# A change to a kernel

A Trainium2 kernel in Tile. Each change is traced through the code before it is run; then its result is given, and at the end why.

## The inputs

From the reference program:

~~~python
D_MODEL = 1024
BATCH = 1
SEQ = 256
DEPTH = 1
DEC_BATCH = 1
DEC_SEQ = 1024
PAST_LEN = 512
GRID_W = 64
MIX_WIDTH = D_MODEL
H_A = 4
DK_A = MIX_WIDTH // 8
DV_A = MIX_WIDTH // 8
H_B = 4
D_HEAD_B = MIX_WIDTH // 16
D_FF = ((8 * D_MODEL // 3 + 127) // 128) * 128
HGRN_CHUNK = 32
Q_BLOCK = 128
ROPE_THETA = 10000.0
N_MOD = 9
EPS = 1e-6
kernel_name = "hymba_hgrn2_diffattn_macaron_dit_step"
_drawn_inputs = setup_inputs
def setup_inputs(seed: int = 0) -> dict:
    key = jax.random.key(seed)
    ks = jax.random.split(key, 24)
    f32 = jnp.float32
    def nrm(k, shape, s=1.0):
        return s * jax.random.normal(k, shape, f32)
    mix_in = 3 * H_A * DK_A + 2 * H_A * DV_A + 3 * H_B * 2 * D_HEAD_B
    mix_out = H_A * DV_A + H_B * 2 * D_HEAD_B
    return {
        "x_prompt": nrm(ks[0], (BATCH, SEQ, D_MODEL)),
        "x_sample": nrm(ks[1], (DEC_BATCH, DEC_SEQ, D_MODEL)),
        "c": nrm(ks[2], (DEC_BATCH, D_MODEL)),
        "cache_attn_k": nrm(ks[3], (DEC_BATCH, DEPTH, PAST_LEN, H_B, 2, D_HEAD_B)),
        "cache_attn_v": nrm(ks[4], (DEC_BATCH, DEPTH, PAST_LEN, H_B, 2 * D_HEAD_B), 0.5),
        "state_hgrn": nrm(ks[5], (DEC_BATCH, DEPTH, 2, H_A, DK_A, DV_A), 0.5),
        "c_ctx": nrm(ks[6], (D_MODEL,)),
        "w_ada": nrm(ks[7], (DEPTH, D_MODEL, N_MOD * D_MODEL), 0.5 * D_MODEL ** -0.5),
        "b_ada": nrm(ks[8], (DEPTH, N_MOD * D_MODEL), 0.02),
        "norm_ffn1": 1.0 + nrm(ks[9], (DEPTH, D_MODEL), 0.05),
        "w_ffn1_in": nrm(ks[10], (DEPTH, D_MODEL, 2 * D_FF), D_MODEL ** -0.5),
        "w_ffn1_out": nrm(ks[11], (DEPTH, D_FF, D_MODEL), D_FF ** -0.5),
        "norm_mix": 1.0 + nrm(ks[12], (DEPTH, D_MODEL), 0.05),
        "w_mix_in": nrm(ks[13], (DEPTH, D_MODEL, mix_in), D_MODEL ** -0.5),
        "w_mix_out": nrm(ks[14], (DEPTH, mix_out, D_MODEL), mix_out ** -0.5),
        "hgrn_lb_logits": nrm(ks[15], (DEPTH + 1, H_A * DK_A), 0.5),
        "hgrn_out_norm": 1.0 + nrm(ks[16], (DEPTH, DV_A), 0.05),
        "attn_q_norm": 1.0 + nrm(ks[17], (DEPTH, D_HEAD_B), 0.05),
        "attn_k_norm": 1.0 + nrm(ks[18], (DEPTH, D_HEAD_B), 0.05),
        "attn_lambda": nrm(ks[19], (DEPTH, 4, D_HEAD_B), 0.1),
        "attn_subln": 1.0 + nrm(ks[20], (DEPTH, 2 * D_HEAD_B), 0.05),
        "norm_ffn2": 1.0 + nrm(ks[21], (DEPTH, D_MODEL), 0.05),
        "w_ffn2_in": nrm(ks[22], (DEPTH, D_MODEL, 2 * D_FF), D_MODEL ** -0.5),
        "w_ffn2_out": nrm(ks[23], (DEPTH, D_FF, D_MODEL), D_FF ** -0.5),
    }
def setup_inputs(seed=0):
    import zlib
    import numpy as np
    out = dict(_drawn_inputs(seed))
    spreads = {}
    factors = {'cache_attn_k': 5.979,
     'cache_attn_v': 4.99,
     'state_hgrn': 8.0,
     'norm_ffn1': 7.363,
     'hgrn_out_norm': 7.363,
     'attn_q_norm': 8.0,
     'attn_lambda': 8.0,
     'attn_subln': 5.978,
     'norm_ffn2': 7.132}
    for name, (base, spread) in spreads.items():
        noise = np.random.default_rng([zlib.crc32(name.encode()), seed]).standard_normal(out[name].shape)
        drawn = base * np.exp(spread * noise) if base else spread * noise
        out[name] = __import__('jax').numpy.asarray(drawn.astype(out[name].dtype))
    for name, factor in factors.items():
        out[name] = (out[name] * factor).astype(out[name].dtype)
    return out
~~~

## The kernel

This version passes the check below. Parts that the changes do not touch are left out, as marked.

~~~python
from collections import deque
from contextlib import ExitStack
import numpy as np
import concourse.bass as bass
import concourse.tile as tile
from concourse import mybir
F32 = mybir.dt.float32
F32R = mybir.dt.float32r
U8 = mybir.dt.uint8
AF = mybir.ActivationFunctionType
ALU = mybir.AluOpType
AX = mybir.AxisListType
PSUM = bass.MemoryType.PSUM
DRAM = bass.MemoryType.DRAM
P = 128
D = 1024
KD = D // P
NS, NP, NC = 1024, 256, 512
NT = NS + NP
TT = NT // P
FF = 2816
NF = FF // P
EPS = 1e-6
LAM_INIT = 0.2
CH = [(0, 512), (512, 512), (1024, 256)]
COND = [0, 0, 1]
FGROUPS = [(f, f + 1) for f in range(0, NF, 2)]
def sub(a, off, dims):
    return bass.AP(tensor=a.tensor, offset=a.offset + off,
                   ap=[list(a.ap[0])] + [list(d) for d in dims])
class Engine:
    def __init__(self, tc, eng):
        self.tc, self.eng, self.pinned = tc, eng, False
    def __getattr__(self, name):
        f = getattr(self.eng, name)
        def call(*a, **k):
            r = f(*a, **k)
            if self.pinned and r is not None:
                self.tc.keep_in_program_order(r)
            return r
        return call
class Engines:
    def __init__(self, tc):
        for n in ("tensor", "vector", "scalar", "gpsimd", "sync"):
            setattr(self, n, Engine(tc, getattr(tc.nc, n)))
    def pin(self, *names):
        for n in ("tensor", "vector", "scalar", "gpsimd", "sync"):
            getattr(self, n).pinned = n in names
class Kern:
    def __init__(self, tc, ins, outs):
        self.tc, self.nc, self.i, self.o = tc, Engines(tc), ins, outs
        self.wq, self.wready, self.side = deque(), deque(), []
        self.h, self.hgen = [None] * 3, [None] * 3
    def pool(self, name, space=None, side=None):
        kw = {} if space is None else {"space": space}
        if space != DRAM:
            kw["reuse_waits"] = "tile"
        if side is not None:
            kw["side"] = side
        return self.tc.tile_pool(name=name, bufs=1, **kw)
    def bank(self, name, cols=512, ps=None):
        pool, bufs = ps or self.ps
        t = pool.tile([P, 512], F32, tag="b", bufs=bufs, name=name)
        return t[:, :cols]
    def wload(self):
        nc = self.nc
        src, name = self.wq.popleft()
        shape = list(src.shape)
        raw = self.wp.tile(shape, F32, tag="wr", bufs=2, name=name + "r")
        nc.sync.dma_start(raw, src)
        hi = self.wp.tile(shape, F32R, tag="wh", bufs=4, name=name + "h")
        nc.scalar.copy(hi, raw)
        lo = self.wp.tile(shape, F32R, tag="wl", bufs=4, name=name + "l")
        nc.gpsimd.tensor_tensor(lo, raw, hi.bitcast(F32), op=ALU.subtract)
        self.wready.append((hi, lo))
    def ahead(self, n):
        while len(self.wready) < n and self.wq:
            self.wload()
    def wpop(self):
        self.ahead(1)
        return self.wready.popleft()
    def wcols(self, w, k0, nk, col, m, name):
        self.wq.append((w[0, k0 * P:(k0 + nk) * P, col:col + m].rearrange("(k p) m -> p k m", p=P), name))
    def tick(self):
        for g in list(self.side):
            if next(g, self) is self:
                self.side.remove(g)
    def finish(self, g):
        if g in self.side:
            for _ in g:
                pass
            self.side.remove(g)
    def finish_all(self):
        while self.side:
            self.tick()
    def mm3(self, out, pairs):
        nc = self.nc
        n = len(pairs)
        for j, (sh, sl, mh, ml) in enumerate(pairs):
            nc.tensor.matmul(out, sh, mh, start=j == 0, stop=False)
            nc.tensor.matmul(out, sh, ml, start=False, stop=False)
            nc.tensor.matmul(out, sl, mh, start=False, stop=j == n - 1)
    def setup(self, cp, tp):
        nc, i = self.nc, self.i
        cc = tp.tile([16, P], F32, tag="cc", bufs=1, name="cc")
        nc.sync.dma_start(cc[0:8, :], i["c"].rearrange("o (r c) -> (o r) c", c=P))
        nc.sync.dma_start(cc[8:16, :], i["c_ctx"].rearrange("(r c) -> r c", c=P))
        self.ident = cp.tile([P, P], F32, name="ident")
        nc.sync.dma_start(self.ident, i["c_ident"])
        self.ones = cp.tile([P, P], F32, name="ones")
        nc.gpsimd.memset(self.ones, 1.0)
        self.nh = cp.tile([P, 8], F32, name="nh")
        nc.gpsimd.memset(self.nh, -0.5)
        vec = tp.tile([104, P], F32, tag="vec", bufs=1, name="vec")
        nc.sync.dma_start(vec[0:72, :], i["b_ada"].rearrange("o (r c) -> (o r) c", c=P))
        for n, k in enumerate(("norm_ffn1", "norm_mix", "norm_ffn2")):
            nc.sync.dma_start(vec[72 + 8 * n:80 + 8 * n, :], i[k].rearrange("o (r c) -> (o r) c", c=P))
        nc.sync.dma_start(vec[96:104, :], i["hgrn_lb_logits"].rearrange("o (r c) -> (o r) c", c=P))
        cs = tp.tile([16, P], F32, tag="cs", bufs=1, name="cs")
        nc.scalar.activation(cs, cc, AF.Silu)
        pc = self.bank("pc", 16)
        nc.tensor.transpose(pc, cs, self.ident[:16, :16])
        self.cst = cp.tile([P, KD, 2, 16], F32, name="cst")
        nc.vector.tensor_copy(
            self.cst, sub(pc, 0, [(1, KD), (8, 2), (0, 16)]))
        pv = self.bank("pv", 104)
        nc.tensor.transpose(pv, vec, self.ident[:104, :104])
        self.vt = cp.tile([P, 104], F32, name="vt")
        nc.vector.tensor_copy(self.vt, pv)
        dl = cp.tile([P, 4], F32, name="dl")
        nc.vector.tensor_tensor(dl, self.vt[:, 96:100], self.vt[:, 100:104], op=ALU.subtract)
        tau = cp.tile([P, 4], F32, name="tau")
        nc.scalar.activation(tau, dl, AF.Tanh, scale=0.5)
        self.c0 = cp.tile([P, 4], F32, name="c0")
        nc.vector.tensor_scalar(self.c0, tau, 0.25, 0.75, op0=ALU.mult, op1=ALU.add)
        self.c1 = cp.tile([P, 4], F32, name="c1")
        nc.vector.tensor_scalar(self.c1, tau, -0.25, 0.25, op0=ALU.mult, op1=ALU.add)
        self.c1n = cp.tile([P, 4], F32, name="c1n")
        nc.vector.tensor_scalar(self.c1n, tau, 0.25, -0.25, op0=ALU.mult, op1=ALU.add)
        self.mt = [cp.tile([P, KD, 2], F32, name=f"mt{j}") for j in range(9)]
        self.sv = {}
        self.cp = cp
    def ada(self, tp, j, bufs):
        nc, i = self.nc, self.i
        ws = []
        def load(k):
            w = tp.tile([P, D], F32, tag="wada", bufs=bufs, name=f"wada{j}_{k}")
            nc.sync.dma_start(w, i["w_ada"][0, k * P:(k + 1) * P, j * D:(j + 1) * D])
            ws.append(w)
        load(0)
        yield
        ps = self.bank(f"ada{j}", 256)
        for k in range(KD):
            if k + 1 < KD:
                load(k + 1)
            for q in range(4):
                nc.tensor.matmul(ps[32 * q:32 * q + 32], self.cst[:, k].rearrange("p a b -> p (a b)"),
                                 ws[k][:, q * 256:(q + 1) * 256], start=k == 0, stop=k == KD - 1,
                                 tile_position=(0, 32 * q))
            yield
        m = tp.tile([P, 256], F32, tag="wada", bufs=bufs, name=f"mada{j}")
        nc.vector.tensor_copy(m, ps)
        yield
        pt = self.bank(f"adat{j}", 256)
        for h in range(2):
            nc.tensor.transpose(pt[:, h * P:(h + 1) * P], m[:, h * P:(h + 1) * P], self.ident)
        nc.vector.tensor_tensor(sub(self.mt[j], 0, [(4, 4), (2, 2), (1, 2)]),
                                sub(pt, 0, [(32, 4), (128, 2), (16, 2)]),
                                sub(self.vt, 8 * j, [(2, 4), (1, 2), (0, 2)]), op=ALU.add)
        if j in (1, 4, 7):
            s = self.cp.tile([P, KD, 2], F32, name=f"sv{j}")
            g = sub(self.vt, 72 + 8 * (j // 3), [(1, KD), (0, 2)])
            nc.vector.scalar_tensor_tensor(s, self.mt[j], 1.0, g, op0=ALU.add, op1=ALU.mult)
            self.sv[j // 3] = s
        if j in (2, 8):
            nc.vector.tensor_scalar(self.mt[j], self.mt[j], 0.5, None, op0=ALU.mult)
    def ada_block(self, tp, hp, b):
        nc, i = self.nc, self.i
        w = hp.tile([P, 2, KD, 256], F32, tag=("hl1", "hh1")[b % 2], name=f"wadb{b}")
        for j in range(2):
            nc.sync.dma_start(w[:, j], i["w_ada"][0, :, j * D + b * 256:j * D + (b + 1) * 256]
                              .rearrange("(k p) m -> p k m", p=P))
        yield
        ps = self.bank(f"adb{b}", P)
        for k in range(KD):
            for q in range(4):
                nc.tensor.matmul(ps[32 * q:32 * q + 32], self.cst[:, k].rearrange("p a b -> p (a b)"),
                                 w[:, q // 2, k, q % 2 * P:(q % 2 + 1) * P], start=k == 0, stop=k == KD - 1,
                                 tile_position=(0, 32 * q))
        m = tp.tile([P, P], F32, tag="mada", bufs=2, name=f"madb{b}")
        nc.vector.tensor_copy(m, ps)
        pt = self.bank(f"adbt{b}", P)
        nc.tensor.transpose(pt, m, self.ident)
        for j in range(2):
            nc.vector.tensor_tensor(self.mt[j][:, 2 * b:2 * b + 2], sub(pt, 64 * j, [(32, 2), (16, 2)]),
                                    sub(self.vt, 8 * j + 2 * b, [(1, 2), (0, 2)]), op=ALU.add)
        if b == 0:
            self.sv[0] = self.cp.tile([P, KD, 2], F32, name="sv1")
        nc.vector.scalar_tensor_tensor(self.sv[0][:, 2 * b:2 * b + 2], self.mt[1][:, 2 * b:2 * b + 2], 1.0,
                                       sub(self.vt, 72 + 2 * b, [(1, 2), (0, 2)]), op0=ALU.add, op1=ALU.mult)
        yield
    def load_x(self, tp, xp, c):
        nc = self.nc
        o, n = CH[c]
        nt = n // P
        xt = xp.tile([P, KD, n], F32, tag=f"x{c}", name=f"x{c}")
        ms = self.cp.tile([P, 4], F32, name=f"ms{c}")
        rows = []
        for t in range(nt):
            r = tp.tile([P, D], F32, tag="xin", bufs=4, name=f"xin{c}_{t}")
            src = self.i["x_sample"][0][o + t * P:o + (t + 1) * P, :] if c < 2 else \
                self.i["x_prompt"][0][t * P:(t + 1) * P, :]
            nc.sync.dma_start(r, src)
            sq = tp.tile([P, D], F32, tag="sqin", bufs=1, name=f"sqin{c}_{t}")
            nc.scalar.activation(sq, r, AF.Square, accum_out=ms[:, t:t + 1])
            rows.append(r)
        for d in range(KD):
            b = self.bank(f"xt{c}_{d}", n)
            for t in range(nt):
                nc.tensor.transpose(b[:, t * P:(t + 1) * P], rows[t][:, d * P:(d + 1) * P], self.ident)
            if d % 2:
                nc.vector.tensor_copy(xt[:, d], b)
            else:
                nc.scalar.copy(xt[:, d], b)
        self.x[c] = xt
        self.ms[c] = ms
    def sumsq(self, tp, c, d):
        nc = self.nc
        n = CH[c][1]
        h = d // 4
        if d % 4 == 0:
            acc = tp.tile([P, n], F32, tag="t", bufs=7, name=f"sacc{c}_{h}")
            nc.scalar.activation(acc, self.x[c][:, d], AF.Square)
            self.acc[c] = [acc] if h == 0 else self.acc[c] + [acc]
        else:
            sq = tp.tile([P, n], F32, tag="t", bufs=7, name=f"sq{c}_{d}")
            nc.scalar.activation(sq, self.x[c][:, d], AF.Square)
            (nc.vector if h else nc.gpsimd).tensor_tensor(self.acc[c][h], self.acc[c][h], sq, op=ALU.add)
    def norm(self, tp, hp, c, which, ms=None, spill=None, step=4, lag=2):
        nc = self.nc
        n = CH[c][1]
        nt = n // P
        if ms is None:
            for _ in range(lag):
                yield
            ms = self.bank(f"pm{which}_{c}", nt)
            for t in range(nt):
                for h in range(2):
                    nc.tensor.matmul(ms[:, t:t + 1], self.acc[c][h][:, t * P:(t + 1) * P], self.ones[:, 0:1],
                                     start=h == 0, stop=h == 1)
        m = tp.tile([P, 4], F32, tag="nm", bufs=2, name=f"nm{which}_{c}")
        nc.vector.tensor_scalar(m[:, :nt], ms[:, :nt], 1.0 / D, EPS, op0=ALU.mult, op1=ALU.add)
        r = tp.tile([P, 4], F32, tag="nr", bufs=2, name=f"nr{which}_{c}")
        nc.gpsimd.tensor_tensor(r[:, :nt], m[:, :nt], self.nh[:, :nt], op=ALU.pow)
        dg = tp.tile([P, nt, P], F32, tag="t", bufs=7, name=f"ndg{which}_{c}")
        nc.vector.tensor_tensor(dg, sub(self.ident, 0, [(0, nt), (1, P)]),
                                sub(r, 0, [(1, nt), (0, P)]), op=ALU.mult)
        if which:
            yield
            yield
        rb = self.bank(f"rb{which}_{c}", n)
        nc.tensor.matmul(rb, self.ones, dg.rearrange("p a b -> p (a b)"), start=True, stop=True)
        hi = hp.tile([P, KD, n], F32R, tag=f"hh{c}", name=f"hh{which}_{c}")
        lo = hp.tile([P, KD, n], F32R, tag=f"hl{c}", name=f"hl{which}_{c}")
        self.h[c] = hi, lo
        if not which:
            yield
        s, sh = self.sv[which], self.mt[3 * which]
        cd = COND[c]
        for d in range(KD):
            t = tp.tile([P, n], F32, tag="t", bufs=7, name=f"nt{which}_{c}_{d}")
            nc.vector.tensor_tensor(t, self.x[c][:, d], rb, op=ALU.mult)
            nc.scalar.activation(t, t, AF.Identity, scale=s[:, d, cd:cd + 1], bias=sh[:, d, cd:cd + 1])
            if d % 2:
                nc.vector.tensor_copy(hi[:, d], t)
                nc.vector.tensor_tensor(lo[:, d], t, hi[:, d].bitcast(F32), op=ALU.subtract)
            else:
                nc.scalar.copy(hi[:, d], t)
                nc.gpsimd.tensor_tensor(lo[:, d], t, hi[:, d].bitcast(F32), op=ALU.subtract)
            if d % step == step - 1 and d < KD - 1:
                yield
        if spill is not None:
            nc.sync.dma_start(spill[c], self.x[c])
    def start_norm(self, c, g):
        self.hgen[c] = g
        self.side.append(g)
    def need(self, c):
        if self.hgen[c] is not None:
            self.finish(self.hgen[c])
            self.hgen[c] = None
        return self.h[c]
    def ffn_units(self, win, wout, name):
        for fs in FGROUPS:
            for f in fs:
                self.wcols(win, 0, KD, f * P, P, f"{name}g{f}")
                self.wcols(win, 0, KD, FF + f * P, P, f"{name}u{f}")
            for f in fs:
                self.wq.append((wout[0, f * P:(f + 1) * P, :], f"{name}o{f}"))
    def ffn(self, tp, gp, g, name, done):
        nc = self.nc
        gt = {}
        def part_in(f, c, wg, wu):
# ... lines 303 to 306 left out
            s = tp.tile([P, n], F32, tag="t", bufs=7, name=f"{name}s{f}_{c}")
# ... lines 308 to 311 left out
            v = tp.tile([P, n], F32, tag="t", bufs=7, name=f"{name}v{f}_{c}")
            nc.vector.tensor_tensor(v, s, pu, op=ALU.mult)
            gh = gp.tile([P, n], F32R, tag=f"gh{f % 2}_{c}", name=f"{name}gh{f}_{c}")
            nc.scalar.copy(gh, v)
            gl = gp.tile([P, n], F32R, tag=f"gl{f % 2}_{c}", name=f"{name}gl{f}_{c}")
# ... lines 317 to 319 left out
        def part_out(fs, c, wo, last):
            n = CH[c][1]
            for d in range(KD):
                po = self.bank(f"{name}po{fs[0]}_{c}_{d}", n)
                ds = slice(d * P, (d + 1) * P)
                self.mm3(po, [(w[0][:, ds], w[1][:, ds], gt[f, c][0], gt[f, c][1]) for f, w in zip(fs, wo)])
                xx = self.x[c][:, d]
                nc.vector.scalar_tensor_tensor(xx, po, g[:, d, COND[c]:COND[c] + 1], xx, op0=ALU.mult, op1=ALU.add)
                if last:
                    done(c, d)
                if d % (2 if last else 4) == 1:
                    self.tick()
# ... lines 332 to 359 left out
    def scratch(self, dp):
        self.v_d = dp.tile([P, TT, 512], F32, name="v_d")
        self.gs_d = dp.tile([P, TT, 512], F32, name="gs_d")
        self.va_d = dp.tile([P, TT, 512], F32, name="va_d")
        self.q_d = [dp.tile([P, 4, NT], F32, name=f"q_d{j}") for j in range(2)]
        self.k_d = [dp.tile([P, 4, 512 + NT], F32, name=f"k_d{j}") for j in range(2)]
        self.mo_d = [dp.tile([P, KD, NT], F32, name=f"mo_d{j}") for j in range(2)]
    def mix_consts(self, mp):
        nc, i = self.nc, self.i
        mf = self.apj.tile([P, 7, 64], F32, tag="qy", bufs=3, name="mf")
        nc.sync.dma_start(mf, i["c_mask"])
        self.mask0 = mp.tile([P, 64], F32, name="mask0")
        nc.vector.tensor_copy(self.mask0, mf[:, 0])
        self.mask = mp.tile([P, 6, 64], U8, name="mask")
        nc.vector.tensor_copy(self.mask, mf[:, 1:7])
        self.gam = mp.tile([P, P], F32, name="gam")
        nc.sync.dma_start(self.gam, i["hgrn_out_norm"][0].partition_broadcast(P))
        self.qg = mp.tile([P, 64], F32, name="qg")
        nc.sync.dma_start(self.qg, i["attn_q_norm"][0].partition_broadcast(P))
        nc.vector.tensor_scalar(self.qg, self.qg, -0.125, None, op0=ALU.mult)
        self.kg = mp.tile([P, 64], F32, name="kg")
        nc.sync.dma_start(self.kg, i["attn_k_norm"][0].partition_broadcast(P))
    def load_rope(self, mp, isk):
        self.rope = mp.tile([P, 2, 8, 64], F32, tag="rope", bufs=1, name=f"rope{isk}")
        self.nc.sync.dma_start(self.rope, self.i["c_rope"])
        r3 = self.rope.rearrange("p a t e -> p (a t) e")
        self.nc.gpsimd.tensor_tensor(r3, r3, sub(self.kg if isk else self.qg, 0, [(0, 16), (1, 64)]), op=ALU.mult)
    def tok_units(self, col, name):
        for kh in range(2):
            self.wcols(self.i["w_mix_in"], 4 * kh, 4, col, 256, f"{name}w{kh}")
    def proj_tok(self, name, emit):
        w = [self.wpop(), self.wpop()]
        for pr in range(TT // 2):
            for _ in self.proj_pair(w, name, emit, pr):
                self.tick()
            if pr == 0:
                self.ahead(2)
# ... lines 397 to 411 left out
    def proj_T(self, name, emit):
        w = self.wpop()
        for c, (o, n) in enumerate(CH):
            hh, hl = self.need(c)
            b = self.bank(f"{name}b{c}", n)
            self.mm3(b, [(w[0][:, k], w[1][:, k], hh[:, k], hl[:, k]) for k in range(KD)])
            emit(c, o, n, b)
            self.tick()
            if c == 0:
                self.ahead(3)
    def proj_v(self, ap, hp):
        nc = self.nc
        def emit(pr, b):
            st = ap.tile([P, 2, 256], F32, tag="s2", bufs=3, name=f"hv{hp}_{pr}")
            nc.scalar.copy(st.rearrange("p a b -> p (a b)"), b)
            nc.sync.dma_start(self.v_d[:, 2 * pr:2 * pr + 2, hp * 256:(hp + 1) * 256], st)
        self.proj_tok(f"hi{hp}", emit)
    def proj_g(self, ap, hp):
        nc = self.nc
        def emit(pr, b):
            st = ap.tile([P, 2, 256], F32, tag="s2", bufs=3, name=f"hg{hp}_{pr}")
            f = st.rearrange("p a b -> p (a b)")
            nc.scalar.activation(f, b, AF.Silu)
            nc.gpsimd.tensor_tensor(f.rearrange("p (a b) -> p a b", a=4), f.rearrange("p (a b) -> p a b", a=4),
                                    sub(self.gam, 0, [(0, 4), (1, P)]), op=ALU.mult)
            nc.sync.dma_start(self.gs_d[:, 2 * pr:2 * pr + 2, hp * 256:(hp + 1) * 256], st)
        self.proj_tok(f"hg{hp}", emit)
    def proj_av(self, ap, g):
        nc = self.nc
        def emit(pr, b):
            st = ap.tile([P, 2, 256], F32, tag="s2", bufs=3, name=f"av{g}_{pr}")
            nc.scalar.copy(st.rearrange("p a b -> p (a b)"), b)
            nc.sync.dma_start(self.va_d[:, 2 * pr:2 * pr + 2, g * 256:(g + 1) * 256], st)
            if pr == 4:
                nc.sync.dma_start(self.o["new_attn_v"][0, 0].rearrange("(t p) h e -> p t (h e)", p=P)
                                  [:, :, g * 256:(g + 1) * 256], st)
        return f"av{g}", emit
    def qk_T(self, ap, y, dst, g, col, name):
# ... lines 450 to 455 left out
        hi = ap.tile([P, 512], F32R, tag="hl", bufs=4, name=name + "hi")
        nc.scalar.copy(hi, b)
        lo = ap.tile([P, 512], F32R, tag="hl", bufs=4, name=name + "lo")
# ... lines 459 to 461 left out
    def proj_qk(self, ap, g, isk):
# ... lines 463 to 465 left out
        def emit(pr, b):
            n = f"{nm}{g}_{pr}"
            b3 = b.rearrange("p (a b) -> p a b", a=8)
            sq = ap.tile([P, 512], F32, tag="s2", bufs=3, name=n + "sq")
            nc.scalar.activation(sq, b, AF.Square)
            m = ap.tile([P, 8], F32, tag="qm", bufs=2, name=n + "m")
            nc.vector.reduce_sum(m, sq.rearrange("p (a b) -> p a b", a=8), axis=AX.X)
            nc.vector.tensor_scalar(m, m, 1.0 / 64, EPS, op0=ALU.mult, op1=ALU.add)
            r = ap.tile([P, 8], F32, tag="qr", bufs=2, name=n + "r")
            nc.gpsimd.tensor_tensor(r, m, self.nh, op=ALU.pow)
            yield
            y = ap.tile([P, 512], F32, tag="qy", bufs=3, name=n + "y")
# ... lines 478 to 485 left out
            if pr < 4:
                t2 = ap.tile([P, 512], F32, tag="s2", bufs=3, name=n + "t")
# ... lines 488 to 503 left out
    def cache_k(self, ap):
        nc = self.nc
        src = self.i["cache_attn_k"][0, 0].rearrange("(t p) h m e -> p t (h m e)", p=P)
        for g in range(2):
            for pr in range(2):
                y = ap.tile([P, 512], F32, tag="qy", bufs=3, name=f"ck{g}_{pr}")
                nc.sync.dma_start(y.rearrange("p (a b) -> p a b", a=2),
                                  src[:, 2 * pr:2 * pr + 2, g * 256:(g + 1) * 256])
                yield
                self.qk_T(ap, y, self.k_d, g, 256 * pr, f"ck{g}_{pr}")
    def hgrn_units(self, hd):
        for col, nm in ((hd * P, "wq"), (1024 + hd * P, "wf"), (1536 + hd * P, "wb")):
            self.wcols(self.i["w_mix_in"], 0, KD, col, P, f"h{hd}{nm}")
    def hgrn_q(self, gp, hd):
        q = gp.tile([P, NT], F32, tag="I", bufs=2, name=f"h{hd}q")
        self.proj_T(f"h{hd}wq", lambda c, o, n, b: self.nc.scalar.copy(q[:, o:o + n], b))
        return q
    def hgrn_in(self, ap, gp, hd, q):
        nc = self.nc
        n_ = f"h{hd}"
        A = gp.tile([P, 2, NT], F32, tag="A", name=n_ + "A")
        B = gp.tile([P, 2, NT], F32, tag="B", name=n_ + "B")
        pr = gp.tile([P, 2, NT], F32, tag="P1", name=n_ + "P1")
        def e_f(dr):
            def e(c, o, n, b):
                t = ap.tile([P, n], F32, tag="s2", bufs=3, name=f"{n_}t{dr}_{c}")
                nc.scalar.activation(t, b, AF.Tanh, scale=0.5)
                nc.vector.tensor_scalar(pr[:, dr, o:o + n], t, self.c1[:, hd:hd + 1], self.c0[:, hd:hd + 1],
                                        op0=ALU.mult, op1=ALU.add)
                nc.gpsimd.tensor_scalar(A[:, dr, o:o + n], t, self.c1n[:, hd:hd + 1], self.c1[:, hd:hd + 1],
                                        op0=ALU.mult, op1=ALU.add)
                nc.vector.tensor_tensor(B[:, 1 - dr, o:o + n], q[:, o:o + n], pr[:, dr, o:o + n], op=ALU.mult)
            return e
# ... lines 537 to 539 left out
    def hgrn(self, ap, gp, hd, arrs):
# ... lines 541 to 544 left out
        sc = gp.tile([P, TT, P], F32, tag="sc", name=n_ + "sc")
        s64 = gp.tile([P, TT, 64], F32, tag="v", name=n_ + "s64")
        I = gp.tile([P, NT], F32, tag="I", bufs=2, name=n_ + "I0")
# ... lines 548 to 550 left out
        def interleave(s):
            I = gp.tile([P, NT], F32, tag="I", bufs=2, name=f"{n_}I{s}")
            nc.scalar.copy(I.rearrange("p (c r j) -> p c r j", r=2, j=s),
                           sub(A, 0, [(2 * s, NT // (2 * s)), (NT + s, 2), (1, s)]))
            return I
        def pairs(I, lv, move):
            banks = []
            for a, e in ((0, 8), (8, 10)):
                b = self.bank(f"{n_}s{lv}_{a}", (e - a) * 64)
                for t in range(a, e):
                    for h in range(2):
                        nc.tensor.matmul(b[64 * h:64 * h + 64, (t - a) * 64:(t - a + 1) * 64],
                                         I[:, t * P + 64 * h:t * P + 64 * h + 64], move(t * P, h), start=True, stop=True,
                                         tile_position=(0, 64 * h))
                banks.append((a, e, b.rearrange("p (a b) -> p a b", b=64)))
            return banks
        for a, e, b in pairs(I, "d", lambda o, h: q[:, o + 64 * h:o + 64 * h + 64]):
            nc.vector.tensor_tensor(s64[:, a:e], b, sub(self.mask0, 0, [(0, e - a), (1, 64)]), op=ALU.mult)
        I = interleave(1)
        st = ap.tile([P, 2, P], F32, tag="st", bufs=1, name=n_ + "st")
# ... lines 571 to 573 left out
        for lv in range(7):
            nb = NT // s
            C = nb // 2
# ... lines 577 to 582 left out
            if lv < 6:
                I = interleave(2 * s)
# ... lines 585 to 598 left out
            p2 = gp.tile([P, nb], F32, tag="P2" if lv % 2 == 0 else "P1", name=f"{n_}P{2 * s}")
# ... lines 600 to 604 left out
        v = gp.tile([P, TT, P], F32, tag="v", name=n_ + "v")
        nc.sync.dma_start(v, self.v_d[:, :, hd * P:(hd + 1) * P])
        yield
        S = gp.tile([P, 2, TT, P], F32, tag="P1", name=n_ + "S")
        fin = ap.tile([P, 2, P], F32, tag="fin", bufs=1, name=n_ + "fin")
        def kt_of(dr, a, e):
            b = self.bank(f"{n_}kt{dr}_{a}", (e - a) * P)
            for t in range(a, e):
                nc.tensor.transpose(b[:, (t - a) * P:(t - a + 1) * P], A[:, dr, t * P:(t + 1) * P], self.ident)
            kt = ap.tile([P, 4, P], F32, tag="hl", bufs=4, name=f"{n_}kt{dr}{a}")
            nc.scalar.copy(kt[:, :e - a].rearrange("p a b -> p (a b)"), b)
            return kt
# ... lines 617 to 645 left out
        for a, e in groups:
            w = (e - a) * P
            gs = ap.tile([P, 4, P], F32, tag="s2", bufs=3, name=f"{n_}gs{a}")[:, :e - a]
# ... lines 649 to 660 left out
            y = ap.tile([P, 4, P], F32, tag="s2", bufs=3, name=f"{n_}y{a}")[:, :e - a]
            nc.scalar.activation(y, b3, AF.Square)
            m = ap.tile([P, 4], F32, tag="hm", bufs=2, name=f"{n_}m{a}")[:, :e - a]
            nc.vector.reduce_sum(m, y, axis=AX.X)
            nc.vector.tensor_scalar(m, m, 1.0 / P, EPS, op0=ALU.mult, op1=ALU.add)
            r = ap.tile([P, 4], F32, tag="hr", bufs=2, name=f"{n_}r{a}")[:, :e - a]
# ... lines 667 to 677 left out
    def mo_T(self, ap, y, kt, a, e, name, ps=None):
        nc = self.nc
        w = (e - a) * P
        b = self.bank(name, w, ps)
        for t in range(e - a):
            nc.tensor.transpose(b[:, t * P:(t + 1) * P], y[:, t], self.ident)
        hi = ap.tile([P, 512], F32R, tag="hl", bufs=4, name=name + "hi")[:, :w]
        nc.scalar.copy(hi, b)
        lo = ap.tile([P, 512], F32R, tag="hl", bufs=4, name=name + "lo")[:, :w]
        nc.vector.tensor_tensor(lo, b, hi.bitcast(F32), op=ALU.subtract)
        nc.sync.dma_start(self.mo_d[0][:, kt, a * P:e * P], hi.bitcast(F32))
        nc.sync.dma_start(self.mo_d[1][:, kt, a * P:e * P], lo.bitcast(F32))
    def att_consts(self, cp, tp):
        nc, i = self.nc, self.i
        self.sg = cp.tile([P, P], F32, name="sg")
        nc.sync.dma_start(self.sg, i["attn_subln"][0].partition_broadcast(P))
        nc.vector.tensor_scalar(self.sg, self.sg, 1.0 - LAM_INIT, None, op0=ALU.mult)
        l4 = tp.tile([P, 4, 64], F32, tag="l4", name="l4")
        nc.sync.dma_start(l4.rearrange("p a b -> p (a b)"),
                          i["attn_lambda"][0].rearrange("a b -> (a b)").partition_broadcast(P))
        lp = tp.tile([P, 2, 64], F32, tag="lp", name="lp")
        nc.vector.tensor_tensor(lp, l4[:, 0:4:2], l4[:, 1:4:2], op=ALU.mult)
        ls = tp.tile([P, 2], F32, tag="ls", name="ls")
        nc.vector.reduce_sum(ls, lp, axis=AX.X)
        nc.scalar.activation(ls, ls, AF.Exp)
        self.nlam = cp.tile([P, 1], F32, name="nlam")
        nc.vector.tensor_tensor(self.nlam, ls[:, 1:2], ls[:, 0:1], op=ALU.subtract)
        nc.vector.tensor_scalar(self.nlam, self.nlam, -LAM_INIT, None, op0=ALU.add)
    def att_load(self, hp, hd):
        nc = self.nc
        n_ = f"a{hd}"
        NK = 512 + NT
        z = hd % 2
        qq = hp.tile([P, 2, NT], F32R, tag=f"hh{z}", name=f"{n_}q")
        kk = hp.tile([P, 2, NK], F32R, tag=f"hl{z}", name=f"{n_}k")
        kl = hp.tile([P, NK], F32R, tag=("hh2", "hl2")[z], name=f"{n_}kl")
# ... lines 714 to 722 left out
    def att_load_v(self, kp, hd):
        nc = self.nc
        v = kp.tile([P, 14, P], F32, tag="av", bufs=2, name=f"a{hd}v")
        nc.sync.dma_start(v[:, 0:4], self.i["cache_attn_v"][0, 0].rearrange("(t p) h e -> p t h e", p=P)[:, :, hd])
        nc.sync.dma_start(v[:, 4:14], self.va_d[:, :, hd * P:(hd + 1) * P])
        return v,
    def attention(self, hp, ap, tp, psS, first, at_last, rest):
        loaded = {0: first}
        pipe, tails = deque(), []
        def step():
            for g in list(tails):
                if next(g, self) is self:
                    tails.remove(g)
        def tail(args):
            g = self.att_tail(tp, *args)
            next(g)
            tails.append(g)
        def acc(hd, a):
            return (tp.tile([P, 4, P], F32, tag="o4", bufs=3, name=f"a{hd}o4{a}"),
                    tp.tile([P, 4], F32, tag="s0", bufs=3, name=f"a{hd}s0{a}"),
                    tp.tile([P, 4], F32, tag="q0", bufs=3, name=f"a{hd}q0{a}"))
        def back():
            blk, t, args = pipe.popleft()
            next(blk)
            if t in (3, 7):
                tail(args)
# ... lines 749 to 790 left out
    def att_sq(self, ap, o, q, name):
        j = ap.tile([P, P], F32, tag="osq", bufs=2, name=name + "osq")
        self.nc.scalar.activation(j, o, AF.Square, accum_out=q)
    def att_prompt(self, ap, psS, hd, loaded, o2, s0, q0):
# ... lines 795 to 797 left out
        S = psS.tile([P, 1536], F32, tag="S", bufs=2, name=f"{n_}S")
# ... lines 799 to 806 left out
        mx = ap.tile([P, 4], F32, tag="pmx", bufs=1, name=f"{n_}mx")
        nc.vector.tensor_reduce(mx, S[:, 0:1024].rearrange("p (a b) -> p a b", a=4), axis=AX.X, op=ALU.min)
        p = ap.tile([P, 4, 256], F32, tag="pp", bufs=1, name=f"{n_}p")
        s1 = ap.tile([P, 2], F32, tag="ps1", bufs=1, name=f"{n_}s1")
# ... lines 811 to 816 left out
        r1 = ap.tile([P, 2], F32, tag="pr1", bufs=1, name=f"{n_}r1")
        nc.vector.reciprocal(r1, s1)
        cf = ap.tile([P, 2], F32, tag="pcf", bufs=1, name=f"{n_}cf")
# ... lines 820 to 826 left out
        aT = ap.tile([P, 4, P], F32, tag="paT", bufs=1, name=f"{n_}aT")
# ... lines 828 to 836 left out
    def att_tail(self, ap, hd, a, e, o4, s0, q0):
# ... lines 838 to 841 left out
        y = ap.tile([P, 4, P], F32, tag="ay", bufs=2, name=f"{n_}y{a}")[:, :ne]
        m = ap.tile([P, 4], F32, tag="am", bufs=2, name=f"{n_}m{a}")[:, :ne]
        r0 = ap.tile([P, 4], F32, tag="ar0", bufs=2, name=f"{n_}r0{a}")[:, :ne]
# ... lines 845 to 848 left out
        r = ap.tile([P, 4], F32, tag="ar", bufs=2, name=f"{n_}r{a}")[:, :ne]
# ... lines 850 to 857 left out
    def att_block(self, ap, psS, hd, t, loaded, o4, s0, q0):
# ... lines 859 to 863 left out
        nt = nk // P
        ps, ss, Ss = [], [], []
        def scores(m):
            S = psS.tile([P, 1536], F32, tag="S", bufs=2, name=f"{n_}S{m}")
            for c in range(nk // kc):
                out = S[:, c * kc:(c + 1) * kc]
                ks = slice(c * kc, (c + 1) * kc)
                r = slice(64 * m, 64 * m + 64)
                nc.tensor.matmul(out, qs[m][:, t * P:(t + 1) * P], k1[m][:, ks], start=True, stop=False)
                nc.tensor.matmul(out, qs[m][r, t * P:(t + 1) * P], kl[r, ks], start=False, stop=True)
            Ss.append(S)
        def soft(m):
            S = Ss[m]
            mx = ap.tile([P, 1], F32, tag="mx", bufs=4, name=f"{n_}mx{m}")
            nc.vector.tensor_reduce(mx, S[:, :nk], axis=AX.X, op=ALU.min)
            p = ap.tile([P, 1536], F32, tag=f"p{m}", bufs=3 - m, name=f"{n_}p{m}")[:, :nk]
            s = s0[:, sl:sl + 1] if m == 0 else ap.tile([P, 1], F32, tag="s1", bufs=2, name=f"{n_}s1")
            nc.scalar.activation(p, S[:, :nk], AF.Exp, bias=mx, scale=-1.0, accum_out=s)
            ps.append(p)
            ss.append(s)
# ... lines 884 to 891 left out
        r1 = ap.tile([P, 1], F32, tag="r1", bufs=2, name=f"{n_}r1")
        nc.vector.reciprocal(r1, ss[1])
        cf = ap.tile([P, 1], F32, tag="cf", bufs=2, name=f"{n_}cf")
# ... lines 895 to 897 left out
        aT = ap.tile([P, 12, P], F32, tag="aT", bufs=1, name=f"{n_}aT")
# ... lines 899 to 912 left out
    def load_mo(self, hp, c, a, e):
        nc = self.nc
        o, n = CH[c]
        if c not in self.mo:
            self.mo[c] = [hp.tile([P, KD, n], F32R, tag=f"{tg}{c}", name=f"mo{tg}{c}") for tg in ("hh", "hl")]
        for j in range(2):
            nc.sync.dma_start(self.mo[c][j][:, a:e].bitcast(F32), self.mo_d[j][:, a:e, o:o + n])
    def load_x2(self, xp, c):
        self.x[c] = xp.tile([P, KD, CH[c][1]], F32, tag=f"x{c}", name=f"xr{c}")
        for d in range(0, KD, 4):
            self.nc.sync.dma_start(self.x[c][:, d:d + 4], self.xd[c][:, d:d + 4])
            yield
    def loads(self, hp, xp):
        for c in range(1, 3):
            for k in range(0, KD, 2):
                self.load_mo(hp, c, k, k + 2)
                if k % 4:
                    yield
            yield from self.load_x2(xp, c)
    def mix_out(self, c, ds, done):
        nc = self.nc
        n = CH[c][1]
        mo = self.mo[c]
        for d in ds:
            w = self.wpop()
            b = self.bank(f"mob{c}_{d}", n)
            self.mm3(b, [(w[0][:, k], w[1][:, k], mo[0][:, k], mo[1][:, k]) for k in range(KD)])
            xx = self.x[c][:, d]
            nc.vector.scalar_tensor_tensor(xx, b, self.mt[5][:, d, COND[c]:COND[c] + 1], xx,
                                           op0=ALU.mult, op1=ALU.add)
            done(c, d)
            self.ahead(3)
            self.tick()
    def out_y(self, tp, c, hf):
        nc = self.nc
        o, n = CH[c]
        dst = self.o["y_sample"][0] if c < 2 else self.o["y_prompt"][0]
        o = o if c < 2 else 0
        yield
        for t in range(n // P):
            r = tp.tile([P, 512], F32, tag="t", bufs=7, name=f"yo{c}_{t}_{hf}")
            b = self.bank(f"yb{c}_{t}_{hf}")
            for q in range(4):
                nc.tensor.transpose(b[:, q * P:(q + 1) * P], self.x[c][:, hf * 4 + q, t * P:(t + 1) * P], self.ident)
            if t % 2:
                nc.vector.tensor_copy(r, b)
            else:
                nc.scalar.copy(r, b)
            nc.sync.dma_start(dst[o + t * P:o + (t + 1) * P, hf * 512:(hf + 1) * 512], r)
            if t % 2:
                yield
def build(tc, ins, outs):
    K = Kern(tc, ins, outs)
    nc = K.nc
    K.x, K.ms, K.acc, K.mo = [None] * 3, [None] * 3, [None] * 3, {}
    K.ffn_units(ins["w_ffn1_in"], ins["w_ffn1_out"], "f1")
    MIX = [["g0", "k0"], ["v1", "k1"], ["g1", "q0"], ["q1", "a0", "a1"]]
    COL = {"v": 512, "g": 2048, "q": 2560, "k": 3072, "a": 3584}
# ... lines 971 to 975 left out
    for c in range(3):
        for d in range(KD):
            K.wcols(ins["w_mix_out"], 0, KD, d * P, P, f"mo{c}_{d}")
    K.ffn_units(ins["w_ffn2_in"], ins["w_ffn2_out"], "f2")
    with ExitStack() as top:
        cp = top.enter_context(K.pool("cp"))
        K.wp = top.enter_context(K.pool("wp"))
        dp = top.enter_context(K.pool("dp", DRAM))
        K.scratch(dp)
        K.xd = [dp.tile([P, KD, n], F32, name=f"xd{c}") for c, (o, n) in enumerate(CH)]
        ps = ExitStack()
        K.ps = ps.enter_context(K.pool("ps", PSUM)), 8
        hp = top.enter_context(K.pool("h"))
        with K.pool("xx", side="right") as xp, K.pool("t1", side="right") as t1:
            with K.pool("t0", side="right") as t0:
                K.setup(cp, t0)
                blocks = [K.ada_block(t0, hp, b) for b in range(4)]
                K.load_x(t0, xp, 0)
                next(blocks[0])
                K.ahead(2)
                for b in range(4):
                    if b < 2:
                        K.load_x(t0, xp, b + 1)
                    if b < 3:
                        next(blocks[b + 1])
                    next(blocks[b])
                K.att_consts(cp, t0)
                norms = [K.norm(t1, hp, c, 0, K.ms[c], step=2) for c in range(3)]
                for b in range(5):
                    for g in norms:
                        next(g, None)
            with K.pool("g", side="right") as gp, K.pool("t2", side="right") as t2:
                def adas():
                    for j in range(2, 9):
                        yield from K.ada(t2, j, 2)
                K.side.append(adas())
                def done1(c, d):
                    K.sumsq(t1, c, d)
                    if d == KD - 1:
                        K.start_norm(c, K.norm(t1, hp, c, 1, spill=K.xd, lag=(1,4,2)[c]))
                K.ffn(t1, gp, K.mt[2], "f1", done1)
            with K.pool("pv", side="right") as ap:
                K.proj_v(ap, 0)
                K.finish_all()
# ... lines 1020 to 1023 left out
        K.mix_consts(mp)
        K.side.append(K.cache_k(ap))
        hg = None
        for hd in range(4):
            q = K.hgrn_q(gp, hd)
            if hg is not None:
                K.finish(hg)
            hg = K.hgrn(ap, gp, hd, K.hgrn_in(ap, gp, hd, q))
            next(hg)
            K.side.insert(0, hg)
            for w in MIX[hd]:
                g = int(w[1])
                if w == "g0":
                    K.load_rope(mp, True)
                elif w == "g1":
                    K.load_rope(mp, False)
                if w[0] == "v":
                    K.proj_v(ap, g)
                elif w[0] == "g":
                    K.proj_g(ap, g)
                elif w[0] == "k":
                    K.proj_tok(*K.proj_qk(ap, g, True))
                elif w[0] == "q":
                    K.proj_tok(*K.proj_qk(ap, g, False))
                elif w == "a0":
                    avs = [[K.wpop(), K.wpop(), *K.proj_av(ap, g)] for g in range(2)]
                    def av(g, prs):
                        for pr in prs:
                            for _ in K.proj_pair(avs[g][:2], *avs[g][2:], pr):
                                K.tick()
# ... lines 1054 to 1062 left out
        K.ps = K.psb = psb.enter_context(K.pool("psb", PSUM)), 2
# ... lines 1064 to 1074 left out
            def done2(c, d):
                K.sumsq(t1, c, d)
                if d == KD - 1:
                    K.start_norm(c, K.norm(t1, hp, c, 2, lag=(2, 2, 1)[c]))
# ... lines 1079 to 1091 left out
                    def done3(c, d):
                        if d % 4 == 3:
                            K.side.append(K.out_y(t1, c, d // 4))
# ... lines 1095 to 1112 left out
_INS = ["x_prompt", "x_sample", "c", "cache_attn_k", "cache_attn_v", "state_hgrn", "c_ctx", "w_ada", "b_ada",
# ... lines 1114 to 1116 left out
_OUTS = {"y_prompt": (1, NP, D), "y_sample": (1, NS, D), "new_attn_k": (1, 1, NP, 4, 2, 64),
         "new_attn_v": (1, 1, NP, 4, P), "new_state": (1, 1, 2, 4, P, P)}
def kernel(**inputs):
# ... lines 1120 to 1124 left out
    ins = {k: nc.dram_tensor(k, a.shape, mybir.dt.from_np(a.dtype), kind="ExternalInput").ap()
           for k, a in arrays.items()}
    outs = {k: nc.dram_tensor(k, s, F32, kind="ExternalOutput").ap() for k, s in _OUTS.items()}
# ... lines 1128 to 1132 left out
~~~

## The check

Each version is built for the chip and then run in the instruction-level simulator with its race detector on. The run must end, and the outputs must be finite and agree with the reference within bounds. A version can fail by a data race, a semaphore race, a deadlock, NaN or inf, wrong values, a read of memory that it has not written, or a refusal by the build. The simulator fills memory that was never written with NaN and refuses most reads of bytes that still belong to an earlier tile. Tile gives a tile its slot at its first write; tiles of one tag take their slots in the order in which the code first writes them, while other ready work may be reordered; a deadlock over slots is found when the kernel is built.

## Change 1, to the kernel above

~~~diff
--- before.py
+++ after.py
@@ -103,8 +103,8 @@
     def setup(self, cp, tp):
         nc, i = self.nc, self.i
         cc = tp.tile([16, P], F32, tag="cc", bufs=1, name="cc")
-        nc.sync.dma_start(cc[0:8, :], i["c"].rearrange("o (r c) -> (o r) c", c=P))
-        nc.sync.dma_start(cc[8:16, :], i["c_ctx"].rearrange("(r c) -> r c", c=P))
+        nc.scalar.dma_start(cc[0:8, :], i["c"].rearrange("o (r c) -> (o r) c", c=P))
+        nc.scalar.dma_start(cc[8:16, :], i["c_ctx"].rearrange("(r c) -> r c", c=P))
         self.ident = cp.tile([P, P], F32, name="ident")
         nc.sync.dma_start(self.ident, i["c_ident"])
         self.ones = cp.tile([P, P], F32, name="ones")
@@ -112,10 +112,10 @@
         self.nh = cp.tile([P, 8], F32, name="nh")
         nc.gpsimd.memset(self.nh, -0.5)
         vec = tp.tile([104, P], F32, tag="vec", bufs=1, name="vec")
-        nc.sync.dma_start(vec[0:72, :], i["b_ada"].rearrange("o (r c) -> (o r) c", c=P))
+        nc.scalar.dma_start(vec[0:72, :], i["b_ada"].rearrange("o (r c) -> (o r) c", c=P))
         for n, k in enumerate(("norm_ffn1", "norm_mix", "norm_ffn2")):
-            nc.sync.dma_start(vec[72 + 8 * n:80 + 8 * n, :], i[k].rearrange("o (r c) -> (o r) c", c=P))
-        nc.sync.dma_start(vec[96:104, :], i["hgrn_lb_logits"].rearrange("o (r c) -> (o r) c", c=P))
+            nc.scalar.dma_start(vec[72 + 8 * n:80 + 8 * n, :], i[k].rearrange("o (r c) -> (o r) c", c=P))
+        nc.scalar.dma_start(vec[96:104, :], i["hgrn_lb_logits"].rearrange("o (r c) -> (o r) c", c=P))
         cs = tp.tile([16, P], F32, tag="cs", bufs=1, name="cs")
         nc.scalar.activation(cs, cc, AF.Silu)
         pc = self.bank("pc", 16)
@@ -199,31 +199,30 @@
         nc.vector.scalar_tensor_tensor(self.sv[0][:, 2 * b:2 * b + 2], self.mt[1][:, 2 * b:2 * b + 2], 1.0,
                                        sub(self.vt, 72 + 2 * b, [(1, 2), (0, 2)]), op0=ALU.add, op1=ALU.mult)
         yield
-    def load_x(self, tp, xp, c):
+    def load_x(self, tp, c, rows):
         nc = self.nc
         o, n = CH[c]
-        nt = n // P
-        xt = xp.tile([P, KD, n], F32, tag=f"x{c}", name=f"x{c}")
-        ms = self.cp.tile([P, 4], F32, name=f"ms{c}")
-        rows = []
-        for t in range(nt):
-            r = tp.tile([P, D], F32, tag="xin", bufs=4, name=f"xin{c}_{t}")
+        ms = self.ms[c] = self.cp.tile([P, 2, 4], F32, name=f"ms{c}")
+        self.rows[c] = rows
+        for t, r in enumerate(rows):
             src = self.i["x_sample"][0][o + t * P:o + (t + 1) * P, :] if c < 2 else \
                 self.i["x_prompt"][0][t * P:(t + 1) * P, :]
             nc.sync.dma_start(r, src)
-            sq = tp.tile([P, D], F32, tag="sqin", bufs=1, name=f"sqin{c}_{t}")
-            nc.scalar.activation(sq, r, AF.Square, accum_out=ms[:, t:t + 1])
-            rows.append(r)
+            for h in range(2):
+                sq = tp.tile([P, 512], F32, tag="t", bufs=7, name=f"sqin{c}_{t}_{h}")
+                nc.scalar.activation(sq, r[:, h * 512:(h + 1) * 512], AF.Square, accum_out=ms[:, h, t:t + 1])
+    def x_T(self, xp, c):
+        nc = self.nc
+        n = CH[c][1]
+        xt = self.x[c] = xp.tile([P, KD, n], F32, tag=f"x{c}", name=f"x{c}")
         for d in range(KD):
             b = self.bank(f"xt{c}_{d}", n)
-            for t in range(nt):
-                nc.tensor.transpose(b[:, t * P:(t + 1) * P], rows[t][:, d * P:(d + 1) * P], self.ident)
+            for t, r in enumerate(self.rows[c]):
+                nc.tensor.transpose(b[:, t * P:(t + 1) * P], r[:, d * P:(d + 1) * P], self.ident)
             if d % 2:
                 nc.vector.tensor_copy(xt[:, d], b)
             else:
                 nc.scalar.copy(xt[:, d], b)
-        self.x[c] = xt
-        self.ms[c] = ms
     def sumsq(self, tp, c, d):
         nc = self.nc
         n = CH[c][1]
@@ -240,7 +239,10 @@
         nc = self.nc
         n = CH[c][1]
         nt = n // P
-        if ms is None:
+        if ms is not None:
+            nc.vector.tensor_tensor(ms[:, 0, :nt], ms[:, 0, :nt], ms[:, 1, :nt], op=ALU.add)
+            ms = ms[:, 0]
+        else:
             for _ in range(lag):
                 yield
             ms = self.bank(f"pm{which}_{c}", nt)
@@ -964,7 +966,7 @@
 def build(tc, ins, outs):
     K = Kern(tc, ins, outs)
     nc = K.nc
-    K.x, K.ms, K.acc, K.mo = [None] * 3, [None] * 3, [None] * 3, {}
+    K.x, K.ms, K.acc, K.rows, K.mo = [None] * 3, [None] * 3, [None] * 3, [None] * 3, {}
     K.ffn_units(ins["w_ffn1_in"], ins["w_ffn1_out"], "f1")
     MIX = [["g0", "k0"], ["v1", "k1"], ["g1", "q0"], ["q1", "a0", "a1"]]
     COL = {"v": 512, "g": 2048, "q": 2560, "k": 3072, "a": 3584}
@@ -990,23 +992,38 @@
             with K.pool("t0", side="right") as t0:
                 K.setup(cp, t0)
                 blocks = [K.ada_block(t0, hp, b) for b in range(4)]
-                K.load_x(t0, xp, 0)
-                next(blocks[0])
-                K.ahead(2)
+                K.load_x(t1, 0, [t0.tile([P, D], F32, tag="xin", bufs=4, name=f"xin0_{t}") for t in range(4)])
+                for b in range(2):
+                    next(blocks[b])
+                K.x_T(xp, 0)
+                norm = K.norm(t1, hp, 0, 0, K.ms[0], step=2)
+                next(norm)
                 for b in range(4):
+                    next(blocks[b])
                     if b < 2:
-                        K.load_x(t0, xp, b + 1)
-                    if b < 3:
-                        next(blocks[b + 1])
-                    next(blocks[b])
-                K.att_consts(cp, t0)
-                norms = [K.norm(t1, hp, c, 0, K.ms[c], step=2) for c in range(3)]
-                for b in range(5):
-                    for g in norms:
-                        next(g, None)
+                        next(blocks[b + 2])
+                    if b == 0:
+                        K.ahead(1)
+                    elif b == 1:
+                        K.ahead(2)
+                        rows = [hp.tile([P, 2, D], F32, tag=t, name="x1" + t) for t in ("hh2", "hl2")]
+                        K.load_x(t1, 1, [r[:, j] for r in rows for j in range(2)])
+                    next(norm, None)
             with K.pool("g", side="right") as gp, K.pool("t2", side="right") as t2:
+                K.load_x(t1, 2, [t2.tile([P, D], F32, tag="wada", bufs=2, name=f"xin2_{t}") for t in range(2)])
                 def adas():
-                    for j in range(2, 9):
+                    for c in range(1, 3):
+                        K.x_T(xp, c)
+                        for _ in K.norm(t1, hp, c, 0, K.ms[c]):
+                            pass
+                        yield
+                    g = K.ada(t2, 2, 2)
+                    next(g)
+                    next(g)
+                    next(g)
+                    yield
+                    yield from g
+                    for j in range(3, 9):
                         yield from K.ada(t2, j, 2)
                 K.side.append(adas())
                 def done1(c, d):
@@ -1016,6 +1033,7 @@
                 K.ffn(t1, gp, K.mt[2], "f1", done1)
             with K.pool("pv", side="right") as ap:
                 K.proj_v(ap, 0)
+                K.att_consts(cp, ap)
                 K.finish_all()
         mixs = ExitStack()
         mp = mixs.enter_context(K.pool("mc", side="right"))
~~~

### Trace

1. The diff, hunk by hunk.
 - `setup`: the loads of `cc` and `vec` move from the sync queue to the scalar queue. Shapes and slices are unchanged.
 - `load_x`: takes a list of row tiles. The squares go in halves to [128,512] tiles of tag `t` (bufs 7), and `ms` becomes [128,2,4].
 - `x_T`: new method holding the transposes, with one bank per `d`, writing `x{c}`.
 - `norm`: a given `ms` has its two halves added first.
 - `build`: adds `K.rows`. Chunk 0 keeps four `xin` tiles in t0, chunk 1 borrows tags `hh2` and `hl2`, and chunk 2 borrows `wada` in t2. Norm 0 is interleaved with the ada blocks; norms 1 and 2 move into `adas`.
 - `att_consts`: moves from t0 to pool `pv`.

2. Scalar-queue loads. `cc` is filled in rows 0:8 and 8:16, and `vec` in 0:72, 72:96 by three loads, and 96:104. All rows of both are still written. The readers are `activation(cs, cc, ...)` and the `pv` transpose. The queue does not order these DMAs before the reads, but Tile puts a semaphore on each of these reads. No cast or accumulate is involved, so the Trainium skill's page "DMA: Bandwidth & Descriptors" allows a plain copy issued from ACT.

3. Are all used elements of `ms` written? For chunk 0, t=0..3 and h=0..1 write `ms[:, h, t:t+1]`, eight elements. For chunk 2, t=0..1 writes columns 0 and 1 of each half, and `norm` reads `:nt` with nt=2. `tensor_tensor(ms[:, 0, :nt], ..., ms[:, 1, :nt])` is an exact in-place add on SBUF, with both inputs starting at partition 0. `ms = ms[:, 0]` is then [128,4], and `ms[:, :nt]` fits. The halves cover columns 0:512 and 512:1024, so the sum still covers 1024 and the divisor D holds.

4. Does norm 0 read modulation columns before they exist? The first `next(norm)` emits the add, `m`, `r`, `dg` and `rb`, then stops at `if not which: yield`. It has not yet reached `s, sh = self.sv[which], ...`.
 - b=0: `next(blocks[0])` creates `sv[0]` and writes columns 0:2. The norm then does d=0,1 (step 2).
 - b=1: block 1 writes 2:4; the norm does d=2,3.
 - b=2: block 2 writes 4:6; the norm does d=4,5.
 - b=3: block 3 writes 6:8; the norm does d=6,7 and ends, with `next(norm, None)` absorbing the stop.
 Each column pair is written directly before its read.

5. Blocks and their weights. Blocks 0 and 1 load into `hl1` and `hh1`. Block 2 loads into `hl1` only after block 0's matmuls are in the code, and block 3 into `hh1` after block 1's. Each block receives exactly two nexts, so all columns are complete. Norm 0 writes `hh0` and `hl0`, which no block uses.

6. Can bank `rb0_0` deadlock? It is held from the first norm step to d=7, while adb0, adbt0, ..., adb3, adbt3 are opened, eight further banks with bufs=8. Strict rotation would make adbt3 wait for `rb`, whose last read comes after adbt3 in the code. Is allocation a rotation? Slots come from a free pool. The passing `ada` also holds its bank over eight ticks while `part_out` opens one bank per `d`. Only rb, one adb and one adbt need be live, so no cycle forms.

7. Chunk 1 rows. [128,2,1024] F32 is 8192 bytes; `hh2` and `hl2` are [128,8,256], also 8192 bytes. Two tiles with j=0,1 give four rows, matching nt=4. `x_T(xp, 1)` reads them in the first tick of `adas`. Norm 1 writes `hh1`/`hl1`, free after blocks 3 and 2. Norm 2 writes `hh2`/`hl2` one tick later, after the row reads in code, so the slots can be released.

8. Chunk 2 rows. Two `wada` slots hold xin2_0 and xin2_1. The next tile of that tag is wada2_0, inside `K.ada(t2, 2, 2)`, which starts only after `x_T(xp, 2)`. Its slot wait depends on squares and transposes already emitted. t2 may lie over t0, whose remaining tiles have all their readers emitted.

9. Is `mt[2]` late for the first `part_out`? In the old code tick 1 was load(0), ticks 2 to 9 were k=0..7, tick 10 the copy and tick 11 the write of `mt[2]`. Now tick 1 is chunk 1 and tick 2 is chunk 2. Tick 3 runs `next(g)` three times: load(0), k=0, k=1. Ticks 4 to 9 are k=2..7, tick 10 the copy, tick 11 `mt[2]`. The number is the same, so any placement of ticks that served before serves now. Later `ada` calls start at tick 12; in the old code `yield from` also went from j=2's end into j=3's load within tick 11. After `yield from g` the new loop does the same, so they are equal throughout.

10. Is `h[1]` set before `part_in` needs it? `need(1)` with `hgen` None simply returns `self.h[1]`, which is None before tick 1. The ffn loop (lines 332 to 359) and its early ticks are left out. What is printed: 11 ticks must fall before the first use of `mt[2]` in `part_out`, so ticks occur within the first group's input phase. Whether one falls before chunk 1 and two before chunk 2 stays unseen. `self.x[1]` is used in `part_out` and `done`, safely after those ticks if that phase holds them.

11. Tag `t`, seven slots. Square tiles have only their own write and are released by it. The norm inside one tick holds `dg` until the `rb` matmul, then one tile per `d`, each finished by its subtract. The inputs of chunk 1's squares are DMAs that wait on nothing held by the norm. No hold-and-wait forms. `x_T` holds each bank only until its copy.

12. Prefetch. `ahead(1)` and then `ahead(2)` leave two ready weights, the total the old `ahead(2)` left, and slots `wh`/`wl` have four.

13. `att_consts` in `pv`: tags `l4`, `lp` and `ls` are new there and total about 1.5 KiB, while gp and t2 are already closed. `sg` and `nlam` stay in `cp`. The printed readers belong to attention, which runs later. t0 also loses the 4 KiB `sqin`, and each `ms` grows by 16 bytes.

14. Weighing. No data hazard or missing write was found, and the tick count looks deliberately preserved. The riskiest new access is `need(1)` and `need(2)` in the first ffn group. What supports it is the norm emitted wholly in ticks 1 and 2, though the calling loop is unseen; if it were too early, the build would stop on None. The held `rb` bank is closed by free-pool allocation. The forecast is a pass.

Verdict before the run: it passes the check (chance of passing: 80 in 100).

### Result

The version passed the check.

## Why change 1 passed

A near version read memory that it had not written, or went out of bounds:

~~~text
RuntimeError: Attempt to read data for sbuf tensor mt2_127 (id: 21) accessed memory that's uninitialized
~~~

From that version to this one:

~~~diff
--- before.py
+++ after.py
@@ -1018,5 +1018,11 @@
                             pass
                         yield
-                    for j in range(2, 9):
+                    g = K.ada(t2, 2, 2)
+                    next(g)
+                    next(g)
+                    next(g)
+                    yield
+                    yield from g
+                    for j in range(3, 9):
                         yield from K.ada(t2, j, 2)
                 K.side.append(adas())
~~~

The easiest break is `mt[2]`, created in `setup` but written only at the end of `ada`; `part_out` reads it as `g`. Tile orders a read after writes already in the code and cannot move a later write ahead of it.

Before the change `mt[2]` was written in tick 11: one tick for `load(0)`, eight for k=0..7, one for the copy `m`, then the write. The change puts two ticks in front, one for each pass of `for c in range(1, 3)`. The three `next(g)` calls before one `yield` do three steps of `ada` in tick 3. Then k=2..7 take ticks 4 to 9, the copy tick 10 and the write tick 11 again.

The near version kept `for j in range(2, 9)` without this catch-up, so its write came in tick 13. Its message names `mt2_127` as uninitialized: a reader had been emitted before the write. The likely reader is the `scalar_tensor_tensor` in `part_out`; the message names only the tensor. The rule comes from the check and the message; the tick counts come from the code.

The trace in hindsight. Step 9 decided it: the write stays in tick 11, as recounted. At least two statements are false. Step 9 says "Later `ada` calls start at tick 12"; `yield from` runs on into j=3's `load(0)` within tick 11, as the same step then says. Step 13 says "The printed readers belong to attention"; the only printed readers of `sg` and `nlam` are the in-place operations inside `att_consts` itself; any later readers are in left-out lines. Step 10 rested on the unseen ffn loop, and the pass settles that `h[1]` and `h[2]` were set in time. The pass also settles the slot doubts of steps 6 and 11 for the build. Nothing here was run on a chip.

To carry over. When work is put in front of a generator advanced by ticks, recount the tick in which each tile it writes is first written, and compare that with the tick before the change and with the tile's first reader.
